# A change to a kernel

A Trainium2 kernel in raw Bass. Each change is traced through the code before it is run; then its result is given, and at the end why.

## The inputs

From the reference program:

~~~python
D_MODEL = 1024
BATCH = 1
SEQ = 512
DEPTH = 2
MEM_LEN = 256
EPS = 1e-6
ATTN_HEADS = 4
ATTN_HEAD_DIM = 64
ATTN_WIDTH = ATTN_HEADS * ATTN_HEAD_DIM
DILATED_PATTERNS = ((128, 1), (512, 4), (2048, 16))
WINDOW_BLOCK = 128
ROPE_THETA = 500000.0
ROPE_DIM = ATTN_HEAD_DIM // 4
CONV_GROUPS = 4
CONV_WIDTH = D_MODEL // 4
CONV_K = 3
GDN_HEADS = 4
GDN_HEAD_DIM = 128
GDN_WIDTH = GDN_HEADS * GDN_HEAD_DIM
GDN_CONV_K = 4
GDN_CHUNK = 64
MIX_WIDTH = ATTN_WIDTH + CONV_WIDTH + GDN_WIDTH
IN_SPLITS = (ATTN_WIDTH, ATTN_WIDTH, ATTN_WIDTH,
             CONV_WIDTH, CONV_WIDTH, CONV_WIDTH,
             GDN_WIDTH, GDN_WIDTH, GDN_WIDTH, GDN_HEADS, GDN_HEADS, GDN_WIDTH)
IN_WIDTH = 3 * ATTN_WIDTH + 3 * CONV_WIDTH + 4 * GDN_WIDTH + 2 * GDN_HEADS
XATTN_HEADS = 4
XATTN_HEAD_DIM = D_MODEL // XATTN_HEADS
XATTN_WIDTH = XATTN_HEADS * XATTN_HEAD_DIM
FFN_HIDDEN = -(-8 * D_MODEL // (3 * 256)) * 256
GRID_W = 64
CTX_LEN = 256
HEAD_DIM = 64
ROPE_THETA_2 = 10000.0
def setup_inputs(seed=0):
    out = dict(first_inputs(seed))
    for name, value in second_inputs(seed + 1).items():
        if name != "x":
            out[name + "_2"] = value
    return out
def setup_inputs(seed=0):
    import zlib
    import numpy as np
    out = dict(_drawn_inputs(seed))
    spreads = {}
    factors = {'gdn_norm': 3.819,
     'norm_xattn_pre': 2.991,
     'norm_xattn_post': 2.98,
     'norm_ffn_pre': 2.729,
     'norm_ffn_post': 3.915,
     'ctx_2': 8.0,
     'c_ctx_2': 3.63,
     'mod_b_2': 8.0,
     'norm_g_2': 8.0,
     'a_q_gain_2': 8.0,
     'a_k_gain_2': 8.0,
     'b_sink_2': 8.0,
     'c_dw_b_2': 60.599,
     'c_ln_g_2': 32.172,
     'c_ln_b_2': 64.0,
     'd_rpb_2': 169.419}
    for name, (base, spread) in spreads.items():
        noise = np.random.default_rng([zlib.crc32(name.encode()), seed]).standard_normal(out[name].shape)
        drawn = base * np.exp(spread * noise) if base else spread * noise
        out[name] = __import__('jax').numpy.asarray(drawn.astype(out[name].dtype))
    for name, factor in factors.items():
        out[name] = (out[name] * factor).astype(out[name].dtype)
    return out
~~~

## The kernel

This version passes the check below. Parts that the changes do not touch are left out, as marked.

~~~python
from contextlib import ExitStack
import numpy as np
import concourse.bass as bass
from concourse import mybir
P = 128
D = 1024
KC = D // P
S = 512
TT = S // P
M = 256
MT = M // P
DEPTH = 2
EPS = 1e-6
AH, AD = 4, 64
GH, GD = 4, 128
GK = 4
CK = 3
XH, XD = 4, 256
FH = 2816
FC = FH // P
ROPE_HALF = 8
NEG = -1.0e30
# ... lines 23 to 28 stand in the diff
QG = 2 * P
BANKS = 8
MOD_RAW = 4
SPLITS = np.cumsum([0, 256, 256, 256, 256, 256, 256, 512, 512, 512, 4, 4, 512]).tolist()
AQ, AK, AV, CB, CG, CX, GQ, GKK, GV, GA, GB, GG, _END = SPLITS
EVEN = np.cumsum([0, 512, 128, 128, 512, 512, 128, 128, 512]).tolist()
def in_jobs():
    jobs = []
    for h in range(GH):
        jobs += [(f"gk{h}", GKK + P * h, P), (f"gq{h}", GQ + P * h, P), (f"gv{h}", GV + P * h, P)]
    jobs.insert(3, ("ab", GA, 2 * GH))
    for c in range(2):
        jobs += [(f"aq{c}", AQ + P * c, P), (f"ak{c}", AK + P * c, P), (f"av{c}", AV + P * c, P)]
    for c in range(2):
        jobs += [(f"cg{c}", CG + P * c, P), (f"cx{c}", CX + P * c, P), (f"cb{c}", CB + P * c, P)]
    jobs += [(f"gg{h}", GG + P * h, P) for h in range(GH)]
    return jobs
def even_jobs():
    names = ["ak", "bk", "av", "bv"]
    at = {"aq": EVEN[0], "ak": EVEN[1], "av": EVEN[2], "ag": EVEN[3],
          "bq": EVEN[4], "bk": EVEN[5], "bv": EVEN[6], "bg": EVEN[7]}
    jobs = [(n, at[n], P) for n in names]
    for n in ("aq", "bq", "ag", "bg"):
        jobs += [(f"{n}{c}", at[n] + P * c, P) for c in range(4)]
    return jobs
def odd_jobs():
    names = ["cv", "cl", "cg", "dq", "dk", "dv", "dg"]
    at = {n: 512 * i for i, n in enumerate(names)}
    jobs = []
    for c in range(4):
        jobs += [(f"cv{c}", at["cv"] + P * c, P, False), (f"cl{c}", at["cl"] + P * c, P, False)]
    for n in ("dk", "dv", "dq", "cg", "dg"):
        jobs += [(f"{n}{c}", at[n] + P * c, P, n in ("dk", "dv")) for c in range(4)]
    return jobs
def weight_chunks():
    out = []
    for l in range(DEPTH):
        out += [("w_in", l, c0, n) for _, c0, n in in_jobs()]
        out += [("w_out", l, P * c, P) for c in range(KC)]
        out += [("w_xkv", l, P * c, P) for c in range(2 * KC)]
        out += [("w_xq", l, P * c, P) for c in range(KC)]
        out += [("w_xo", l, P * c, P) for c in range(KC)]
        for j in range(FC):
            out += [("w_gate_up", l, P * j, P), ("w_gate_up", l, FH + P * j, P)]
        out += [("w_down", l, P * c, P) for c in range(KC)]
    out += [("ev_w_in_2", 0, c0, n) for _, c0, n in even_jobs()]
    out += [("ev_w_out_2", 0, P * c, P) for c in range(KC)]
    out += [("od_w_in_2", 0, c0, n) for _, c0, n, _ in odd_jobs()]
    out += [("od_w_out_2", 0, P * c, P) for c in range(KC)]
    return out
def weight_tiles():
    return sum(FC if name == "w_down" else KC for name, *_ in weight_chunks()) // KC
def packed_weights(inputs):
    blocks = []
    for name, l, c0, n in weight_chunks():
        w = inputs[name][l][:, c0:c0 + n]
        if n < P:
            w = np.pad(w, ((0, 0), (0, P - n)))
        blocks.append(w.reshape(-1, P, P))
    blocks = np.concatenate(blocks)
    tiles = blocks.reshape(-1, KC, P, P).transpose(0, 2, 1, 3)
    return np.ascontiguousarray(tiles.reshape(-1, P, KC * P))
class Columns:
    def __init__(self):
        self.at, self.n = {}, 0
    def add(self, name, width):
        self.at[name] = (self.n, width)
        self.n += width
    def __getitem__(self, name):
        return self.at[name]
def param_columns():
    c = Columns()
    for l in range(DEPTH):
        for name in ("mix_pre", "mix_post", "mem", "x_pre", "x_post", "f_pre", "f_post"):
            c.add(f"{name}{l}", KC)
        c.add(f"conv_short{l}", 2 * CK)
        c.add(f"conv_gdn{l}", 12 * GK)
        c.add(f"gdn_norm{l}", 1)
        c.add(f"dt_bias{l}", GH)
        c.add(f"a_log{l}", GH)
# ... lines 109 to 217 left out
    def __init__(self, known=None):
        self.known = known
        self.marks, self.count, self.jobs, self.tiles = {}, {}, {}, 0
        self.uses, self.next_bank, self.held = [0] * BANKS, 0, set()
        self.tiles_by = {}
        self.sem = None
    def mark(self, event, name, value):
        assert event not in self.marks, event
        self.marks[event] = name, value
    def done(self, name, *key, by=1):
        self.count[name] = self.count.get(name, 0) + by
        self.mark((name, *key), name, self.count[name])
        return self.sem(name), by
    def loaded(self, name, *key):
        return self.done(name, *key, by=16)
    def when(self, *event):
        name, value = self.known.marks[event] if self.known else ("start", 1)
        if name == "bank_free":
            n, use = self.known.jobs[value]
            name, value = f"bank_free{n}", use + 1
        return self.sem(name), value
    def claim(self, pe, banks, *key, hold=False):
        n = self.next_bank
        while n in self.held:
            n = (n + 1) % BANKS
        self.next_bank = (n + 1) % BANKS
        assert key not in self.jobs, key
        self.jobs[key] = n, self.uses[n]
        if self.uses[n]:
            pe.wait_ge(self.sem(f"bank_free{n}"), self.uses[n])
        self.uses[n] += 1
        if hold:
            self.held.add(n)
        return banks[n]
    def release(self, *key):
        self.held.discard(self.jobs[key][0])
    def filled(self, *key):
        return self.done("bank_filled", *key)
    def bank(self, eng, banks, *key):
        eng.wait_ge(*self.when("bank_filled", *key))
        return banks[self.known.jobs[key][0] if self.known else 0]
    def freed(self, *key, also=None):
        n = self.known.jobs[key][0] if self.known else 0
        if also:
            self.mark(also, "bank_free", key)
        return self.sem(f"bank_free{n}"), 1
    def tile_used(self, *key):
        self.tiles += 1
        if key:
            self.mark(("bank_filled", *key), "w_used", self.tiles)
        return self.sem("w_used"), 1
def build(nc, dram, out, book):
    f32, f32r, i32 = mybir.dt.float32, mybir.dt.float32r, mybir.dt.int32
    ALU, ACT, AX = mybir.AluOpType, mybir.ActivationFunctionType, mybir.AxisListType
    done, loaded, when = book.done, book.loaded, book.when
    pc, cc = param_columns(), const_columns()
    ctx = ExitStack()
    sems = {}
    def sem(name):
        if name not in sems:
            sems[name] = ctx.enter_context(nc.semaphore(name))
        return sems[name]
    book.sem = sem
    def sb(stack, name, shape, dt=f32):
        return stack.enter_context(nc.sbuf_tensor(name, shape, dt))
    with ctx:
        hT = sb(ctx, "hT", [P, KC, S])
        w_raw = sb(ctx, "w_raw", [P, RAW, KC * P])
        w_hi = sb(ctx, "w_hi", [P, SPLIT, KC * P], f32r)
        w_lo = sb(ctx, "w_lo", [P, SPLIT, KC * P], f32r)
        par = sb(ctx, "par", [P, pc.n])
        con = sb(ctx, "con", [P, cc.n])
        rope_t = sb(ctx, "rope_t", [P, 2, S])
        rstd = sb(ctx, "rstd", [P, S])
        mod = sb(ctx, "mod", [P, DEPTH, 3 * KC, 2])
        ctx_spread = sb(ctx, "ctx_spread", [P, M])
        mod_gain = sb(ctx, "mod_gain", [P, 2, KC])
        col = sb(ctx, "col", [P, 256])
        with ExitStack() as a1:
            a_hi = sb(a1, "a_hi", [P, KC, S], f32r)
            a_lo = sb(a1, "a_lo", [P, KC, S], f32r)
            tmp = sb(a1, "tmp", [P, KC, S])
            with ExitStack() as a1n:
                sb(a1n, "columns", [P, KC * 4])
                sq = sb(a1n, "sq", [P, 2, S])
                sqacc = sb(a1n, "sqacc", [P, S])
                spread = sb(a1n, "spread", [P, S])
        with ExitStack() as a5:
            mod_raw = sb(a5, "mod_raw", [P, MOD_RAW, D])
            mod_cond = sb(a5, "mod_cond", [P, 2, D])
            mod_part = sb(a5, "mod_part", [P, 2, D])
        with ExitStack() as a2:
            x_inv = sb(a2, "x_inv", [P, TT, S])
            xt_inv = sb(a2, "xt_inv", [P, TT, S])
# ... lines 312 to 327 stand in the diff
            with ExitStack() as u1a:
                a_qk = sb(u1a, "a_qk", [P, 4, S])
                a_v = sb(u1a, "a_v", [P, 2, S])
                cv_in = sb(u1a, "cv_in", [P, 3, S])
                a_vt = sb(u1a, "a_vt", [P, TT, AH * AD])
                s_buf = sb(u1a, "s_buf", [P, 6, S])
                p_t = sb(u1a, "p_t", [P, TT, S])
                cmask = sb(u1a, "cmask", [P, S])
                pad = sb(u1a, "pad", [P, 2, S + 8])
                acc = sb(u1a, "acc", [P, 2, S])
                pos = sb(u1a, "pos", [P, S], i32)
                ab = sb(u1a, "ab", [8, S])
            with ExitStack() as u1b:
                attn_t = sb(u1b, "attn_t", [P, TT, S])
                k_dec = sb(u1b, "k_dec", [P, TT, S])
                v_beta = sb(u1b, "v_beta", [P, TT, S])
                dec = sb(u1b, "dec", [P, TT, S])
                state = sb(u1b, "state", [P, 2, S])
                yv = sb(u1b, "yv", [P, 4, S])
                o_t = sb(u1b, "o_t", [P, GH, S])
            with ExitStack() as u1c:
                y_mix = sb(u1c, "y_mix", [P, KC, S])
        with ExitStack() as u2:
            xq = sb(u2, "xq", [P, KC, S])
            xk = sb(u2, "xk", [P, KC, M])
            xv = sb(u2, "xv", [P, KC, M])
            y_x = sb(u2, "y_x", [P, KC, S])
            m_in = sb(u2, "m_in", [P, KC, M])
            m_hi = sb(u2, "m_hi", [P, KC, M], f32r)
            m_lo = sb(u2, "m_lo", [P, KC, M], f32r)
            xvt = sb(u2, "xvt", [P, MT, D])
            x_s = sb(u2, "x_s", [P, 3, M])
            x_pt = sb(u2, "x_pt", [P, MT, S])
        with ExitStack() as u3:
            f_hi = sb(u3, "f_hi", [P, FC, S], f32r)
            f_lo = sb(u3, "f_lo", [P, FC, S], f32r)
            ctx_sq = sb(u3, "ctx_sq", [P, KC, M])
        with ExitStack() as u4:
            cT = sb(u4, "cT", [P, KC, M])
            with ExitStack() as u5:
                e_q = sb(u5, "e_q", [P, 2 * CC, S + M])
                e_kd = sb(u5, "e_kd", [P, 4, S + M])
                e_vt = sb(u5, "e_vt", [P, 6, 2 * P])
                bmask = sb(u5, "bmask", [P, 3 * P])
                e_t = sb(u5, "e_t", [P, 2, S + M])
                with ExitStack() as u5a:
                    e_s = sb(u5a, "e_s", [P, 6, S + M])
                    e_pt = sb(u5a, "e_pt", [P, 2, 6, QG])
                    e_gate_u = sb(u5a, "e_gate_u", [P, 3, S + M])
                with ExitStack() as u5b:
                    e_raw = sb(u5b, "e_raw", [P, 4, S + M])
        with ExitStack() as u7:
            d_s = sb(u7, "d_s", [P, 6, S + M])
            d_pt = sb(u7, "d_pt", [P, 2, 6, QG])
            with ExitStack() as u6:
                d_k = sb(u6, "d_k", [P, CC, S + M])
                d_vt = sb(u6, "d_vt", [P, 6, 4 * P])
                d_q = sb(u6, "d_q", [P, CC, S])
                d_g = sb(u6, "d_g", [P, CC, S])
                c_g = sb(u6, "c_g", [P, CC, S])
                c_y = sb(u6, "c_y", [P, CC, S])
                with ExitStack() as u6a:
                    c_u = sb(u6a, "c_u", [P, CC, S + CT - 1])
                with ExitStack() as u6b:
                    d_bias2 = sb(u6b, "d_bias2", [P, 2, 15 * GW])
        with ExitStack() as u8:
            sb(u8, "context", [P, KC * M])
            d_v = sb(u8, "d_v", [P, CC, S + M])
        banks = [ctx.enter_context(nc.psum_tensor(f"bank{i}", [P, 512], f32)) for i in range(BANKS)]
        def C(name, a=0, b=None):
            at, w = cc[name]
            return con[:, at + a:at + (w if b is None else b)]
        def G(name, c):
            return par[:, pc[name][0] + c:pc[name][0] + c + 1]
        def head(ap, h):
            return ap[:, P * h:P * h + P]
        ones, ident = C("ones"), C("ident")
        filled, freed = book.filled, book.freed
        def claim(pe, *key, hold=False):
            return book.claim(pe, banks, *key, hold=hold)
# ... lines 408 to 410 left out
        next_tile = {"hi": 0, "lo": 0}
# ... lines 412 to 421 left out
            for t in range(next_tile["hi"], min(upto, tiles)):
# ... lines 423 to 426 left out
                next_tile["hi"] = t + 1
# ... lines 428 to 441 left out
        def product_steps(pe, key, inputs, kc=KC, width=P, need=None):
# ... lines 443 to 513 left out
        def pre_norm_act(act, key, gain, src, hi, n, sources, before_rms=(), after=None):
# ... lines 515 to 523 left out
        def squares_act(act, key, src, n, wait=None, after=None):
# ... lines 525 to 539 left out
        def sum_squares_dve(dve, key, n, after=None, count=KC):
# ... lines 541 to 554 left out
        def column_rows_pe(pe, out, columns, diagonal):
            for t, column in enumerate(columns):
# ... lines 557 to 563 left out
        def pre_norm_dve(dve, key, gain, src, hi, lo, n, before_rms=()):
# ... lines 565 to 572 left out
        def post_norm_act(act, key, y, after=None, rms=True):
# ... lines 574 to 706 left out
        def attention_dve(dve, key, units, s, before=None, between=None):
# ... lines 708 to 1531 left out
        def mod_high_act(act, i, part, first=0, last=KC):
            p, _, sl, n, w = part
            for c in range(first, last):
                act.wait_ge(*when("scaled", i, p, c))
                act.activation(b_hi[:, c, sl], mod_tmp(i)[:, c % 2, sl], ACT.Identity, bias=mod[:, i, c, w:w + 1])\
# ... lines 1537 to 1541 left out
        def mod_chunks_dve(dve, i, part, first=0, last=KC):
# ... lines 1543 to 1545 left out
            for c in range(first, last + 1):
# ... lines 1547 to 1554 left out
                if c > first:
                    e = c - 1
                    dve.wait_ge(*when("hi", i, p, e))
                    dve.scalar_tensor_tensor(out=b_lo[:, e, sl], in0=t[:, e % 2, sl],
                                             scalar=mod[:, i, e, w:w + 1], in1=b_hi[:, e, sl].bitcast(f32),
                                             op0=ALU.add, op1=ALU.subtract).then_inc(*done("shifted_in", i, p, e))
        def both(name, columns=0):
            return [(f"{name}/lat", b_hi, b_lo, S), (f"{name}/ctx", b_hi[:, :, S:], b_lo[:, :, S:], M + columns)]
# ... lines 1563 to 1567 left out
        def even_high_in_act(act, c):
            act.wait_ge(*when("mod_gain", 0, 0))
            act.wait_ge(*when("h", "f_post", DEPTH - 1, c))
            act.activation(b_hi[:, c, LAT], hT[:, c, :], ACT.Copy, scale=mod_gain[:, 0, c:c + 1])\
               .then_inc(*done("e_hi", c))
        def even_low_in_dve(dve, c):
            dve.wait_ge(*when("e_hi", c))
            dve.scalar_tensor_tensor(out=b_lo[:, c, LAT], in0=hT[:, c, :], scalar=mod_gain[:, 0, c:c + 1],
                                     in1=b_hi[:, c, LAT].bitcast(f32), op0=ALU.mult, op1=ALU.subtract)\
               .then_inc(*done("e_lo", c))
        def even_begin_act(act):
# ... lines 1579 to 1581 left out
            act.activation(b_hi[:, :, SHIFT], mod[:, 0, 0:KC, :], ACT.Copy).then_inc(*done("shift_hi"))
# ... lines 1583 to 1589 left out
        def even_begin_dve(dve, y):
# ... lines 1591 to 1603 left out
            dve.tensor_tensor(b_lo[:, :, SHIFT], mod[:, 0, 0:KC, :], b_hi[:, :, SHIFT].bitcast(f32), ALU.subtract)\
# ... lines 1605 to 1826 left out
        def even_high_act(act, c):
            act.wait_ge(*when("e_gated", c))
            split_act(act, e_q[:, c, :], c, ("e_mix",), n=S + M, hi=b_hi[:, :, :S + M])
# ... lines 1830 to 1843 left out
        def even_gate_dve(dve):
# ... lines 1845 to 1850 left out
            def low(c):
                split_dve(dve, e_q[:, c, :], c, ("e_mix",), n=S + M, hi=b_hi, lo=b_lo)
# ... lines 1853 to 2126 left out
        def odd_high_act(act, c):
            act.wait_ge(*when("odd_gated", c))
            split_act(act, odd_value(c), c, ("d_mix",), hi=b_hi)
# ... lines 2130 to 2146 left out
        def odd_out_dve(dve):
# ... lines 2148 to 2151 left out
            def low(c):
                split_dve(dve, odd_value(c), c, ("d_mix",), hi=b_hi, lo=b_lo)
# ... lines 2154 to 2162 left out
        def second_pe(pe):
# ... lines 2164 to 2186 left out
            group_tiles_pe(pe, [(1, 0), (1, 1)], [("d_y", b_hi, b_lo, S)], inputs_ready(("d_mix",)))
            for c in range(2, KC):
                product(pe, (1, c), [("d_y", b_hi, b_lo, S)])
# ... lines 2190 to 2708 left out
    inputs = {k: np.asarray(v) for k, v in inputs.items()}
# ... lines 2710 to 2723 left out
~~~

## The check

Each version is built for the chip and then run in the instruction-level simulator with its race detector on. The run must end, and the outputs must be finite and agree with the reference within bounds. A version can fail by a data race, a semaphore race, a deadlock, NaN or inf, wrong values, a read of memory that it has not written, or a refusal by the build. The simulator fills memory that was never written with NaN and refuses most reads of bytes that still belong to an earlier tile.

## Change 1, to the kernel above

~~~diff
--- before.py
+++ after.py
@@ -23,6 +23,7 @@
 QH = 8
 CC = 4
 CT = 31
+BW = 784
 NROW = 8
 GW = 64
 RAW, SPLIT = 3, 3
@@ -312,16 +313,16 @@
             at_mat = sb(a2, "at_mat", [P, TT, S])
             rel_t = sb(a2, "rel_t", [P, TT, S])
         with ExitStack() as a3:
-            b_hi = sb(a3, "b_hi", [P, KC, S + M + 2], f32r)
-            b_lo = sb(a3, "b_lo", [P, KC, S + M + 2], f32r)
+            b_hi = sb(a3, "b_hi", [P, KC, BW], f32r)
+            b_lo = sb(a3, "b_lo", [P, KC, BW], f32r)
             e_gate_a = sb(a3, "e_gate_a", [P, 2, S + M])
         with ExitStack() as a4:
-            sb(a4, "inputs", [P, KC * (S + M + 2) * 2])
+            sb(a4, "inputs", [P, KC * BW * 2])
             d_bias = sb(a4, "d_bias", [P, 2, 15 * GW])
             col_mask = sb(a4, "col_mask", [P, GW])
         top = ExitStack()
         ctx.enter_context(top)
-        sb(top, "region_a", [P, KC * (S + M + 2) * 2 + KC * M])
+        sb(top, "region_a", [P, KC * BW * 2 + KC * M])
         with ExitStack() as u1:
             g_qkv = sb(u1, "g_qkv", [P, 12, S])
             g_gate = sb(u1, "g_gate", [P, GH, S])
~~~

### Trace

1. The diff, in order.
 - Hunk 1 adds the constant `BW = 784`.
 - Hunk 2 widens `b_hi` and `b_lo` from `S + M + 2` = 770 to 784 columns per chunk, in 8 chunks. `e_gate_a` behind them shifts.
 - Hunk 2 also widens the spacer `inputs`, which shifts `d_bias` and `col_mask`.
 - Hunk 2 also widens `region_a`, the reservation under which the a-stacks alias.
 - No semaphore, bank or loop changes.

2. Sizes per partition. Each `b` buffer was 8*770*4 = 24640 bytes and is now 8*784*4 = 25088. The pair goes from 49280 to 50176. `region_a` goes from 49280 + 8192 = 57472 to 50176 + 8192 = 58368, a growth of 896 bytes. The whole total cannot be formed because lines are left out. The growth is small.

3. Does each a-stack still fit under `region_a`?
 - a1 with a1n: three buffers of 16384 = 49152, `columns` 8*4*4 = 128, `sq` 4096, `sqacc` 2048, `spread` 2048. The total is 57472.
 - a2: the tensors printed are 4*8192 = 32768.
 - a3: 50176 + 2*768*4 = 56320.
 - a4: 50176 + 7680 + 256 = 58112.
 - a5: 16384 + 8192 + 8192 = 32768.
 All are at most 58368, so `sb(top, "region_a", [P, KC * BW * 2 + KC * M])` covers them and nothing spills into the u-stacks.

4. Do slices follow the new stride? `b_hi[:, c, LAT]`, `b_lo[:, :, SHIFT]` and `b_hi[:, :, S:]` index the tensors symbolically, with chunk stride now 3136 bytes. `split_act(... n=S + M, hi=b_hi[:, :, :S + M])` cuts at 768 columns. The highest used column should be 769, given the old width, so columns 770 to 783 need no writer. `even_begin_act` writes `b_hi[:, :, SHIFT]` from `mod[:, 0, 0:KC, :]`, shape [P, 8, 2] on both sides. No instruction operand's shape depends on 784.

5. Do latent writes of `b_lo` now catch live `tmp` chunks? `tmp` chunk e sits at 32768 + 2048e.
 - Chunk 2: 31360..33408 touches `tmp` chunk 0.
 - Chunk 4: 37632..39680 touches 2 and 3.
 - Chunk 7: 47040..49088 touches 6 and 7.
 Under the old base, chunk 2 at 30800..32848 touched 0, chunk 4 at 36960..39008 touched 2 and 3, and chunk 7 at 46200..48248 touched 6 and 7. The latent write to chunk c still meets only `tmp` chunks up to c, and `even_high_in_act` waits on `when("h", "f_post", DEPTH - 1, c)`. This aliasing keeps its shape.

6. Does `b_lo` still stop before `sq`? `sb(a1n, "columns", [P, KC * 4])` occupies 49152..49280, so `sq` begins at 49280. That was exactly the old end of `b_lo`. The spacer remains 128 bytes. `b_lo` now spans 25088..50176, and `sq` starts 896 bytes inside it.

7. Which live bytes collide? Chunk 7 of `b_lo` starts at 47040, so column 560 lies at 49280. Columns 560..767, part of the context, share bytes with `sq[:, 0, 0:208]`. If SHIFT is the last pair, columns 768 and 769 lie at 50112..50120, on `sq[:, 0, 208:210]`. Latent columns end at 49088 and escape. Chunks 0 to 6 escape too.

8. Are both used together? `even_high_in_act` and `even_low_in_dve` put `hT` times a gain into `b`, without a `rstd` factor. The latent sum of squares therefore has to be produced beside those inputs. `squares_act` is a ScalarE step filling two slots, and slot 0 would be rewritten by even chunks. `even_begin_dve` writes `b_lo[:, :, SHIFT]` on VectorE, and `both` hands `b_lo[:, :, S:]` to PE products. The bodies of `squares_act` and of the begin routines are left out, so the exact waits are unseen.

9. Could an existing wait order them? The two engines and PE have separate instruction streams, joined only by semaphores, as the Trainium skill's architecture page states. The old layout made `sq` and `b` disjoint to the byte, so the schedule had no reason to carry an edge between a square and a shift or context column. The visible waits, `when("e_hi", c)` and `when("h", ...)`, name chunks of `b` and `hT`; neither covers a slot of `sq`. Had an edge existed by chance, squares would replace chunk 7's low part and values would go wrong.

10. Other neighbours: `e_gate_a` and `d_bias` already lay over `sq` and `sqacc` from 49280. They now begin at 50176 and reach 56320 and 57856. `e_gate_a` newly meets `spread` (55424..57472), a weaker second candidate.

11. Weighing: space, shapes and the `tmp` overlap hold. The stale `columns` spacer puts `sq` slot 0 over live columns of `b_lo` chunk 7, with unordered ScalarE writes against VectorE writes or PE reads. The forecast is a data race, with wrong values behind it.

Verdict before the run: it fails with a data race (chance of passing: 8 in 100).

### Result

The version failed with a data race.

~~~text
RaceCondition: Single-core race (core 0)
WRITE(b_lo) without proper synchronization with prior op WRITE(sq) which is Activation instruction #1215, but this WRITE is only synchronized with Activation instructions through #1214.
Prior Instruction I-17852 : ACT Activation out=[dt.float32@sq_set:[[1024, 128], [1, 512]]] in=[dt.float32@hT_set:[[4096, 128], [1, 512]], 0, 1, 0] func=ActivationFunctionType.Square  update:S[sq]++1
Current Instruction I-23104 : DVE TensorScalarPtr wait:S[hi]>=148 out=[dt.float32r@b_lo_set+6000:[[6272, 128], [1, 256]]] in=[dt.float32@e_t_set+1280:[[1536, 128], [1, 256]], dt.float32@mod_set+15:[[96, 128], [1, 1]], dt.float32@b_hi_set+6000:[[6272, 128], [1, 256]]] op0=AluOpType.add reverse0=False op1=AluOpType.subtract reverse1=False apply_transpose=False is_tensor_scalar_addr=False is_scalar_tensor_tensor=True is_tensor_tensor_scan=False negate_second_output=False  update:S[shifted_in]++1
~~~

## Trying a fix

Steps 6 and 7 found this fault. In the message, the DVE write `b_lo_set+6000` is 7*784 + 512, chunk 7's context; ACT #1215 squares `hT` chunk 0 into `sq` slot 0. The spacer `columns` must end where `b_lo` now ends, at 50176.

~~~diff
--- before.py
+++ after.py
@@ -300,5 +300,5 @@
             tmp = sb(a1, "tmp", [P, KC, S])
             with ExitStack() as a1n:
-                sb(a1n, "columns", [P, KC * 4])
+                sb(a1n, "columns", [P, KC * (2 * BW - 3 * S)])
                 sq = sb(a1n, "sq", [P, 2, S])
                 sqacc = sb(a1n, "sqacc", [P, S])
~~~

The spacer becomes 8*32*4 = 1024 bytes, so `sq` starts at 50176, the end of `b_lo`. `spread` starts at 56320, where `e_gate_a` ends, so step 10's second candidate goes too. The a1 total becomes 58368, exactly `region_a`, which needs no growth. The shifted chunks of `b_lo` meet the same `tmp` chunks as before. The remaining risk is a changed overlap in left-out code that the first race hid. Chance of passing: 91 in 100.

The patched version passed the check.

The pass confirms that moving `sq` to byte 50176 removes the reported overlap and that the same move uncovers no other fault in this check; the patched version was not run on a chip. The patch cures the fault by making the two tensors disjoint, adds no wait, and keeps the widening whole. It uses the 896 bytes that change 1 had left free behind a1: a1 again fills `region_a` to the last byte, as it did before change 1 (57472 of 57472).

## Why change 1 failed

The rule that decides the case is that two engines that touch the same bytes, at least one of them to write, need waits that order the two accesses. It comes from the message, and the Trainium skill's architecture page also calls unsynced concurrent access to the same memory a real hazard, so a chip could lose either the squares or the low part (not run). Before the change the spacer `columns` kept these writes on separate bytes, so no wait was needed.

The trace in hindsight. The forecast was right. Step 6 decided it, by placing `sq` 896 bytes inside the new `b_lo`; step 7 found the columns.

Step 9 is wrong to list `when("e_hi", c)` and `when("h", ...)` as the visible waits. The printed `mod_chunks_dve` also has `when("hi", i, p, e)`, and that is the wait in the message. Its claim that "neither covers a slot of `sq`" does not follow from the names: a wait on the increment of an Activation compute instruction also covers earlier Activation compute instructions, as the message's "through #1214" shows. The wait here stops one instruction short of the `Square`.

The message lists the `Square` as the prior instruction, and an edge in that order would have put the low part over that `Square`'s output.

Step 8 rested on left-out bodies and looked to `even_begin_dve` for the VectorE write, and step 9's missing edge was an inference from the old layout. The message settles both: the write is the `scalar_tensor_tensor` of `mod_chunks_dve`, and no wait orders it after the square.

The second candidate in step 10, `e_gate_a` over `spread`, is not settled by these runs: the message does not name it, and the patch removes that overlap as well.

To carry over. When a buffer in one of several overlaid stacks is widened, recompute the byte start of each tensor in the sibling stacks, spacers with their own size formula included. A region that is still large enough does not show that tensors once disjoint remain so. A new overlap is a fault where two engines use the shared bytes, at least one of them to write, and no wait or barrier orders the two uses, or where one use destroys a value still needed.
